# Two-layer transformer trunk: two attention mixers, convolutional gated MLPs and layer norms

A Trainium2 kernel in raw Bass, and a series of changes to it. Each change is traced through the code, then its result is given.

The kernel carries 256 tokens of width 2048 through two layers, each an attention mixer and a gated MLP with a residual and a layer norm after each. Weights stream in two-row-tile chunks through a four-slot ring: SP loads `raw`, ScalarE writes the high part `w_hi`, VectorE writes the remainder `w_lo`, and TensorE sums three products per k into PSUM banks. Semaphores such as `raw_in`, `high_ready`, `low_ready` and `chunks_used` pass a chunk from engine to engine, and `acc_free` returns an accumulator bank once it has been read. `residual` adds a bank pair into `res` and gathers `bn_stats` rows for `layer_norm`; in the last group before a norm, the right half of tile 1 finishes separately in `RIGHT_BANK`. Many dependencies inside one engine go through `Links`, which attaches an increment to an instruction and waits for it.

## The inputs

The reference program's inputs, by name, type and shape:

~~~text
x: float32 [1, 256, 2048]
a_w_qkv: float32 [1, 2048, 2560]
a_w_o: float32 [1, 2048, 2048]
a_sinks: float32 [1, 32]
rel_bias: float32 [32, 32]
b_w_qkvf: float32 [1, 2048, 6176]
b_f_bias: float32 [1, 32]
b_w_o: float32 [1, 2048, 2048]
ffn_w_up: float32 [2, 2048, 11264]
ffn_conv_w: float32 [2, 3, 11264]
ffn_conv_b: float32 [2, 11264]
ffn_w_down: float32 [2, 5632, 2048]
ln_g: float32 [2, 2, 2048]
ln_b: float32 [2, 2, 2048]
~~~

## The kernel

This version passes the check below. Parts that the changes do not touch are left out, as marked.

~~~python
import math
from contextlib import ExitStack
import concourse.bass as bass
from concourse import mybir
FP32 = mybir.dt.float32
F32R = mybir.dt.float32r
ALU = mybir.AluOpType
ACT = mybir.ActivationFunctionType
P = 128
D = 2048
SEQ = 256
MT = SEQ // P
PLACES = (48, 48, 48, 48)
PLACED = D // P * SEQ + 64
DEPTH = 2
HD = 64
HEADS = D // HD
KV_HEADS = 4
BUCKETS = 32
MAX_DIST = 128
D_FF = 5632
COLS = 512
KT = D // P
FT = D_FF // P
HG = 8
GROUPS = HEADS // HG
UP_PAIRS = D_FF // COLS
OUT_GROUPS = D // COLS
RING = 4
AHEAD = 3
LOW_AHEAD = 2
HALVED = 3
X_PIECES = [slice(0, 2 * P), slice(2 * P, COLS)] + [slice(i * COLS, (i + 1) * COLS) for i in range(1, D // COLS)]
ALPHA = (2 * DEPTH) ** 0.25
SCALE = HD ** -0.5
LN_EPS = 1e-5
DVE_FULL = (0, 1, 2, 4, 6)
FULLS = len(DVE_FULL)
MASKED = -3.0e38
SPAN = 3 * P
PAIRS = HG // 2
FIRST_PAIR = 2
KC = KT // 2
FC = FT // 2
CH_A_KV = 0
CH_A_Q = CH_A_KV + KC
CH_O = [CH_A_Q + GROUPS * KC]
CH_UP = [CH_O[0] + OUT_GROUPS * KC]
CH_DOWN = [CH_UP[0] + 2 * UP_PAIRS * KC]
CH_B = CH_DOWN[0] + OUT_GROUPS * FC
# ... lines 51 to 53 left out
CH_END = CH_DOWN[1] + OUT_GROUPS * FC
TURN_A_KV = 0
TURN_A_Q = (2, 0)
TURN_O = [tuple(t + GROUPS // 2 for t in TURN_A_Q)]
TURN_UP = [tuple(t + 2 for t in TURN_O[0])]
TURN_DOWN = [tuple(t + UP_PAIRS for t in TURN_UP[0])]
TURN_B = tuple(t + 2 for t in TURN_DOWN[0])
# ... lines 61 to 63 left out
LATE = KT - KT // GROUPS
OUT_DONE = 2 * KT - KT // GROUPS
WOVEN_OUT = [(i, k) for ks in (range(LATE), range(LATE, KT)) for i in range(2) for k in ks]
def bucket(dist):
    exact = BUCKETS // 2
    if dist < exact:
        return dist
    return min(BUCKETS - 1, exact + int(math.log(dist / exact) / math.log(MAX_DIST / exact) * (BUCKETS - exact)))
class Links:
    def __init__(self, eng, sem):
        self.eng, self.sem, self.base, self.n = eng, sem, 0, 0
    def link(self, ins):
        ins.then_inc(self.sem, 1)
        self.n += 1
        self.eng.wait_ge(self.sem, self.base + self.n)
    def enter(self, i, per):
        self.start, self.per = self.n + (self.base if isinstance(self.base, int) else 0), per
        self.base, self.n = i * per + self.start, 0
    def leave(self, turns):
        assert self.n == self.per, (self.n, self.per)
        self.base, self.n = self.start + turns * self.per, 0
def trunk(nc, x, a_w_qkv, a_w_o, a_sinks, rel_bias, b_w_qkvf, b_f_bias, b_w_o,
          ffn_w_up, ffn_conv_w, ffn_conv_b, ffn_w_down, ln_g, ln_b, out):
    ctx = ExitStack()
    with ctx:
        def sb(name, shape, dt=FP32, where=ctx):
            return where.enter_context(nc.sbuf_tensor(name, shape, dt))
        def sem(name):
            return ctx.enter_context(nc.semaphore(name))
# ... lines 93 to 159 left out
        ps = ctx.enter_context(nc.psum_tensor("ps", [P, 8, COLS], FP32))
        S_BANK, O_BANK, PT_BANK, X_BANK = 4, 6, 7, 4
        RIGHT_BANK = X_BANK + 1
        FIRST_BANK, AGAIN_BANK = X_BANK + 3, X_BANK + 2
        rel_dram = nc.dram_tensor("rel_by_distance", (HEADS, SPAN), FP32).ap()
        cum_dram = nc.dram_tensor("minus_cumulated_decay", (HEADS, SEQ), FP32).ap()
# ... lines 166 to 249 left out
        def k_tiles(w):
            return w.rearrange("(k p) n -> p k n", p=P)
        def bank(s, m):
            return ps[:, 2 * s + m, :]
        half_rows = [slice(0, HD), slice(HD, P)]
        def backwards(src):
            return src.rearrange("p (b t) -> p b t", t=P)[:, :, ::-1]
        def shift_bank(t):
            return X_BANK + (t + 1) % 4
        def wait_free(eng, s, turns):
            for m in range(MT):
                eng.wait_ge(acc_free[s][m], turns)
        @block.sync
        def _(sp):
            def load_input(i):
                sp.dma_start(res[:, :, X_PIECES[i]], x[0].rearrange("(m p) d -> p m d", p=P)[:, :, X_PIECES[i]]).then_inc(res_in[i], 16)
            def load_chunk(w, col, b4, loc, c):
                if not (isinstance(b4, int) and 4 * b4 + loc < RING):
                    sp.wait_ge(low_ready, b4 * 4 + (loc - RING + 1))
                sp.dma_start(raw[:, loc % RING], w[:, 2 * c:2 * c + 2, bass.ds(col, COLS)]).then_inc(raw_in[loc % RING], 16)
            def load_group(w, col, b4, loc0, chunks):
                for c in range(chunks):
                    load_chunk(w, col, b4, loc0 + c, c)
# ... lines 273 to 301 left out
            for i in range(OUT_GROUPS):
                cols = slice(i * COLS, (i + 1) * COLS)
                sp.wait_ge(fin_ready, 2 * i + 1)
                sp.dma_start(ov[:, 0, cols], res[:, 0, cols]).then_inc(out_done, 16)
            sp.wait_ge(out_done, 16 * MT * OUT_GROUPS)
        @block.gpsimd
        def _(gp):
# ... lines 309 to 313 left out
            gp.dma_start(sinks[:, 0, :], a_sinks[0:1, :].to_broadcast([P, HEADS])).then_inc(gp_in, 16)
            gp.dma_start(relT[:, :], rel_bias.rearrange("b h -> h b"), allow_slow_non_contiguous=True).then_inc(gp_in, 16)
            gp.dma_start(cg[0:2 * FT, :, :].rearrange("p m (a b) -> p (m a) b", b=P)[:, 0:3, :],
                          ffn_conv_w[0].rearrange("w (t p) -> t w p", p=P)).then_inc(par_in, 16)
# ... lines 318 to 334 left out
            for n in range(GROUPS):
# ... lines 336 to 338 left out
                for lo, hi, at in ((P, SPAN, 0), (0, P, P)):
                    gp.dma_start(bias[:, :, lo:hi], bass.AP(rel_dram.tensor, off + at, [[1, P], [SPAN, HG], [1, hi - lo]])).then_inc(gp_in, 16)
                gp.wait_ge(gp_in, n * 32 + 64)
                gp.sem_inc(bias_ready, 1)
            gp_loads = 32 + 32 * GROUPS
            def scale_piece(l, s, count, i, loads):
                row_g, row_b = ln_g[l, s:s + 1, :], ln_b[l, s:s + 1, :]
                cols = slice(i * COLS, (i + 1) * COLS)
                gp.dma_start(lnp[:, 0, :], row_g[:, cols].to_broadcast([P, COLS])).then_inc(gp_in, 16)
                gp.dma_start(lnp[:, 1, :], row_b[:, cols].to_broadcast([P, COLS])).then_inc(gp_in, 16)
                gp.wait_ge(xt_low, KC * (count + 2))
                gp.wait_ge(gp_in, loads)
# ... lines 351 to 357 left out
            def first_conv_weights(l):
                for h in range(2):
                    wait_free(gp, h, TURN_UP[l][h])
                    gp.tensor_copy(cw[:, h], convcol[:, l, :, h * FT:h * FT + 4]).then_inc(cw_ready, 1)
            def conv_weights(l, n):
                for h in range(2):
                    wait_free(gp, h, n + TURN_UP[l][h])
                    gp.tensor_copy(cw[:, h], convcol[:, l, :, bass.ds(n * 4 + h * FT, 4)]).then_inc(cw_ready, 1)
            def pairs(l, count, loads):
                for i in range(OUT_GROUPS):
                    conv_weights(l, i + 1)
                    scale_piece(l, 0, count, i, i * 32 + (loads + 32))
                with gp.Fori(OUT_GROUPS + 1, UP_PAIRS) as n:
                    conv_weights(l, n)
                return loads + 32 * OUT_GROUPS
            gp.wait_ge(par_ready, 5)
            first_conv_weights(0)
            gp_loads = pairs(0, 0, gp_loads)
            gp.wait_ge(chunks_used, CH_B)
            gp.dma_start(wf[:, :, :], k_tiles(b_w_qkvf[0])[:, :, 3 * D:3 * D + HEADS]).then_inc(wf_in, 16)
            gp.dma_start(fbc[:, :], b_f_bias.rearrange("a h -> h a"), allow_slow_non_contiguous=True).then_inc(wf_in, 16)
            gp.wait_ge(xt_low, KC * 3)
            gp.wait_ge(cum_ready, 1)
# ... lines 381 to 384 left out
            for n in range(GROUPS):
                gp.wait_ge(scores_used, n * HG + GROUPS * HG)
                off = n * (HG * SEQ)
                gp.dma_start(bias[:, :, P:SPAN], bass.AP(cum_dram.tensor, off, [[0, P], [SEQ, HG], [1, 2 * P]])).then_inc(gp_in, 16)
                gp.dma_start(bias[:, :, 0:P], bass.AP(cum_dram.tensor, off, [[0, P], [SEQ, HG], [1, P]])).then_inc(gp_in, 16)
                gp.wait_ge(gp_in, n * 64 + (gp_loads + 32))
                def add_query(a, m):
                    return gp.tensor_tensor(bias[:, :, a:a + P], bias[:, :, a:a + P],
                                            cumq[:, m, bass.ds(n * HG, HG)].unsqueeze(2).to_broadcast([P, HG, P]), ALU.add)
# ... lines 394 to 404 left out
            pairs(1, 2, gp_loads)
            gp.wait_ge(chunks_used, CH_DOWN[1])
            gp.dma_start(gain[:, :], ln_g[1, 1:2, :].to_broadcast([P, D])).then_inc(full_in, 16)
            gp.memset(coef[:, :, :], 0.0)
            own.link(gp.memset(rows[:, :], 0.0))
            for row, src in ((0, ln_g), (32, ln_g), (96, ln_b)):
                gp.dma_start(rows[row:row + 1, :], src[1, 1:2, :]).then_inc(rows_in, 16)
            gp.memset(coef[:, :, 96:97], 1.0).then_inc(coef_ready, 1)
        @block.scalar
        def _(act):
            own = Links(act, act_own)
            def load_table(func):
                own.link(act.activation(warm[:, :], ident[:, 0:1], func))
# ... lines 418 to 422 left out
            def split_half(c, a):
                if c == 0 and a == 0:
                    act.wait_ge(raw_half_in, 16)
                else:
                    act.wait_ge(raw_in[c], 16)
                act.activation(w_hi[:, c, a], raw[:, c, a], ACT.Copy).then_inc(high_ready if a else half_high, 1)
            def split(b4, loc):
                if isinstance(b4, int) and 4 * b4 + loc >= CH_END:
# ... lines 431 to 436 left out
                if not (isinstance(b4, int) and 4 * b4 + loc < RING):
                    act.wait_ge(chunks_used, b4 * 4 + (loc - RING + 1))
                act.activation(w_hi[:, loc % RING], raw[:, loc % RING], ACT.Copy).then_inc(high_ready, 1)
            def slots(b4, loc0, nk=KT):
                for k in range(nk):
                    if k == nk - 2:
                        split(b4, loc0 + k // 2 + AHEAD)
                    yield k
                    if k % 2 == 0 and k != nk - 2:
                        split(b4, loc0 + k // 2 + AHEAD)
            def split_run(b4, loc0, count):
                while loc0 % 4 and count:
                    split(b4, loc0)
                    loc0, count = loc0 + 1, count - 1
                if count >= 8:
                    with act.Fori(0, count // 4) as i:
                        for c in range(4):
                            split(i + (b4 + loc0 // 4), c)
                    loc0, count = loc0 + count // 4 * 4, count % 4
                for c in range(count):
                    split(b4, loc0 + c)
# ... lines 458 to 483 left out
            def q_copy(s):
                act.activation(qT[:, 0:2, :].rearrange("p a (m t) -> p (a m) t", t=P), backwards(bank(s, 0)), ACT.Copy, scale=SCALE)\
                   .then_inc(acc_free[s][0], 1)
            def turned_copy(dst, s, scale=1.0):
                act.activation(dst[:, 0:2, :], bank(s, 0).rearrange("p (a t) -> p a t", a=2), ACT.Copy, scale=scale)\
                   .then_inc(acc_free[s][0], 1)
# ... lines 490 to 500 left out
            def spread_sums(q, quads):
                act.wait_ge(rden_ready, quads + (q + 1))
                act.wait_ge(oT_turned, quads)
                act.activation(rden_by_row[:, q, :].rearrange("p (j d) -> p j d", d=HD),
                               rden[:, q, :].unsqueeze(2).to_broadcast([P, MT * 4, HD]), ACT.Copy).then_inc(rden_spread, 1)
            def out_high(q, quads, kt, reverse):
                act.wait_ge(oT_ready, quads + (q + 1))
                src = oT[:, q].rearrange("p a t -> p (a t)")
                act.activation(oh[:, bass.ds(kt + 2 * q, 2), :].rearrange("p a (m t) -> p (a m) t", t=P),
                               backwards(src) if reverse else src.rearrange("p (a t) -> p a t", t=P), ACT.Copy).then_inc(oT_high, 1)
# ... lines 511 to 522 left out
            def layer_norm(xi):
                act.wait_ge(var_ready, xi)
                act.activation(sd[:, :], var[:, :], ACT.Sqrt).then_inc(sd_ready, 1)
            def normalise(i):
                cols = slice(i * 2 * P, (i + 1) * 2 * P)
                act.activation(res[:, 0, cols], res[:, 0, cols], ACT.Identity, scale=rstd[:, 2, 0:1],
                               bias=nmr[:, 0:1]).then_inc(z0_ready, 1)
# ... lines 530 to 540 left out
            def mixer_a():
# ... lines 542 to 544 left out
                for k in slots(CH_A_Q // 4, 0):
                    if k == 0:
                        act.wait_ge(chunks_used, CH_A_Q)
                        act.activation(vv[:, 0, 0:KV_HEADS * HD], bank(0, 0)[:, KV_HEADS * HD:], ACT.Copy)
                        both = tok[:, 0, :].rearrange("p (h c d) -> p h c d", c=2, d=HD)
# ... lines 550 to 555 left out
                def turn(n, b4, nk=KT):
                    act.wait_ge(chunks_used, CH_A_Q + n * KC)
                    q_copy(n % 2)
                    for k in slots(b4, 0, nk):
                        attention_slot(k, (n - 1) * HG, (n - 1) * 2, (n - 1) * 4, True)
# ... lines 561 to 563 left out
            def mixer_b():
                def turn(n, b4, first=False, nk=KT):
                    if not first:
                        load_table(ACT.Exp)
                        act.wait_ge(pv_done, n * HG + (GROUPS - 1) * HG)
                        act.wait_ge(chunks_used, n * (3 * KC) + CH_B)
                        act.activation(vv[:, 1, :], bank(0, 1), ACT.Copy).then_inc(acc_free[0][1], 1)
                    for k in slots(b4, 0, nk):
# ... lines 572 to 579 left out
                    if nk > KT:
                        return
                    act.wait_ge(chunks_used, n * (3 * KC) + (CH_B + KC))
                    turned_copy(qT, 0, SCALE)
                    for k in slots(b4, KC):
# ... lines 585 to 587 left out
                        if first and k == 7:
                            act.wait_ge(decay_u, 1)
                            act.activation(fs[4][:, :], fs[3][:, :], ACT.Ln).then_inc(decay_ln, 1)
                    act.wait_ge(chunks_used, n * (3 * KC) + (CH_B + 2 * KC))
                    turned_copy(kT, 1)
                    for k in slots(b4, 2 * KC):
# ... lines 594 to 600 left out
            def conv(dst, h, l, n, j0, wait_sem, wait_val):
                if j0 == 0:
                    act.wait_ge(chunks_used, n * (2 * KC) + (CH_UP[l] + (h + 1) * KC))
                    act.wait_ge(cw_ready, n * 2 + (l * 2 * UP_PAIRS + h + 1))
                    act.wait_ge(wait_sem, wait_val)
# ... lines 606 to 608 left out
            def up_finish(k, l, n):
                if k in (1, 3):
                    conv(cu, 1, l, n, k - 1, hid_low, n + l * UP_PAIRS)
                if k == 9:
                    act.wait_ge(prod_ready, n + (l * UP_PAIRS + 1))
                    act.activation(hid_h[:, bass.ds(n * 4, 4), :], cu[:, :, :], ACT.Copy).then_inc(hid_high, 1)
            def mlp(l):
                def turn(n, b4, first=False):
                    for k in slots(b4, 0):
                        if first:
# ... lines 619 to 639 left out
                for i in range(2):
                    cols = slice(i * D // 2, (i + 1) * D // 2)
                    act.activation(rows_hi[:, cols], rows[:, cols], ACT.Copy).then_inc(rows_high, 1)
                    split_run(b4, (i + 1) * FC + AHEAD, FC)
                split_run(b4, 3 * FC + AHEAD, FC - AHEAD)
# ... lines 645 to 667 left out
            for i in range(OUT_GROUPS):
                cols = slice(i * COLS, (i + 1) * COLS)
                act.wait_ge(fin_ready, 2 * i + 2)
                act.dma_start(ov[:, 1, cols], res[:, 1, cols]).then_inc(out_done, 16)
        @block.vector
        def _(dve):
            own = Links(dve, dve_own)
            def split(b4, loc):
# ... lines 676 to 682 left out
                if not (isinstance(b4, int) and 4 * b4 + loc < RING):
                    dve.wait_ge(chunks_used, b4 * 4 + (loc - RING + 1))
                s = loc % RING
                dve.tensor_tensor(w_lo[:, s], raw[:, s], w_hi[:, s].bitcast(FP32), ALU.subtract).then_inc(low_ready, 1)
            def split_half(c, a):
                if a:
# ... lines 689 to 691 left out
                dve.tensor_tensor(w_lo[:, c, a], raw[:, c, a], w_hi[:, c, a].bitcast(FP32), ALU.subtract)\
                   .then_inc(low_ready if a else half_low, 1)
            def slots(b4, loc0, nk=KT, after_norm=False):
                for k in range(nk):
                    if k == nk - 2 and not after_norm:
# ... lines 697 to 700 left out
            def split_run(b4, loc0, count):
                while loc0 % 4 and count:
                    split(b4, loc0)
                    loc0, count = loc0 + 1, count - 1
                if count >= 8:
                    with dve.Fori(0, count // 4) as i:
                        for c in range(4):
                            split(i + (b4 + loc0 // 4), c)
                    loc0, count = loc0 + count // 4 * 4, count % 4
                for c in range(count):
                    split(b4, loc0 + c)
# ... lines 712 to 729 left out
            def full_tile(l, s, k, b):
                return dve.tensor_scalar(cg[:, k % 4, :], ps[:, b, (k % 2) * SEQ:(k % 2 + 1) * SEQ],
                                         lncol[:, 0, l, s, k:k + 1], lncol[:, 1, l, s, k:k + 1], ALU.mult, ALU.add)
# ... lines 733 to 740 left out
            def xt_full_tiles(xi, l, s, g):
                if g >= 2:
                    dve.wait_ge(xt_low, KC * xi + g - 1)
                dve.wait_ge(xt_turned, KC * xi + g + 1)
                full_tile(l, s, 2 * g, X_BANK + g % 4)
                full_tile(l, s, 2 * g + 1, X_BANK + g % 4).then_inc(xt_full, 1)
# ... lines 747 to 753 left out
            def q_copy(s):
                dve.tensor_scalar(qT[:, 2:4, :].rearrange("p a (m t) -> p (a m) t", t=P), backwards(bank(s, 1)), SCALE, None, ALU.mult)\
                   .then_inc(acc_free[s][1], 1)
            def turned_copy(dst, s, scale=None):
                src = bank(s, 1).rearrange("p (a t) -> p a t", a=2)
                if scale is None:
                    dve.tensor_copy(dst[:, 2:4, :], src).then_inc(acc_free[s][1], 1)
                else:
                    dve.tensor_scalar(dst[:, 2:4, :], src, scale, None, ALU.mult).then_inc(acc_free[s][1], 1)
# ... lines 763 to 777 left out
            def copy_probs(j, hc):
                dve.wait_ge(probsT_turned, hc + (j + 1))
                if j >= 4:
                    dve.wait_ge(pv_done, hc + 2 * (j // 2 - 1))
                dve.tensor_copy(probT[:, j % 4, :], ps[:, PT_BANK, 0:SPAN]).then_inc(probsT_ready, 1)
# ... lines 783 to 789 left out
            def out_copy(q, hc, quads):
                dve.wait_ge(oT_low, quads)
                dve.wait_ge(pv_done, hc + 4 * (q + 1))
                dve.tensor_copy(oT[:, q], ps[:, O_BANK, :].rearrange("p (a t) -> p a t", t=SEQ)).then_inc(o_ready, 1)
            def out_norm(q, quads):
                dve.wait_ge(oT_turned, quads + (q + 1))
                dve.wait_ge(o_ready, quads + (q + 1))
                dve.tensor_tensor(oT[:, q], ps[:, S_BANK + q, :].rearrange("p (a t) -> p a t", t=SEQ), oT[:, q],
                                  ALU.mult).then_inc(oT_ready, 1)
# ... lines 799 to 806 left out
                if k in range(FIRST_PAIR, FIRST_PAIR + 2 * PAIRS + 1, 2):
                    i = (k - FIRST_PAIR) // 2
                    for c in range(2):
                        if i >= 1:
                            copy_probs(2 * (i - 1) + c, hc)
                    for c in range(2):
                        if i < PAIRS:
                            reduce_scores(2 * i + c, hc, group, sink)
                if k == 9:
                    one_over_sums(0, hc, sink)
                    out_copy(0, hc, quads)
                if k == 11:
                    one_over_sums(1, hc, sink)
                if k == 13:
                    out_norm(0, quads)
                    out_copy(1, hc, quads)
                    out_norm(1, quads)
                if k == 14:
                    out_low(0, quads, kt, sink)
                if k == 15:
                    out_low(1, quads, kt, sink)
            def residual(s, turn, used, n, pieces, tile0=0):
                if pieces:
                    dve.wait_ge(res_ready, pieces)
                cols = bass.ds(n * COLS, COLS)
                for m in range(MT):
                    if tile0:
                        dve.wait_ge(last_left if m else last_tile0, tile0)
                    else:
                        dve.wait_ge(chunks_used, used)
                    dve.scalar_tensor_tensor(res[:, m, cols], res[:, m, cols], ALPHA, bank(s, m), ALU.mult, ALU.add)\
                       .then_inc(acc_free[s][m], 1)
                    dve.wait_ge(acc_free[s][m], turn + 1)
                    if m == 0:
                        last = dve.bn_stats(stats[:, 0, bass.ds(n, 1), :].rearrange("p a b -> p (a b)"), res[:, 0, cols])
                        if tile0:
                            own.link(last)
                            last = dve.bn_aggr(mv[:, 0, :], stats[:, 0, 0:OUT_GROUPS, :].rearrange("p a b -> p (a b)"))
                    for half in range(2 if m == 1 else 0):
                        part = bass.ds(n * COLS + half * SEQ, SEQ)
                        if tile0 and half == 1:
                            dve.wait_ge(chunks_used, used)
                            dve.tensor_tensor(res[:, 1, part], res[:, 1, part], ps[:, RIGHT_BANK, 0:SEQ], ALU.add).then_inc(last_whole, 1)
                            dve.wait_ge(last_whole, tile0)
                        last = dve.bn_stats(stats[:, 1, bass.ds(n * 2 + half, 1), :].rearrange("p a b -> p (a b)"), res[:, 1, part])
                        if half == 0:
                            own.link(last)
                return last
            def out_residual(l, n):
                s = (n + 1) % 2
                used = CH_O[l] + (OUT_DONE // 2 if n == 0 else (n + 1) * KC)
                return residual(s, TURN_O[l][s] + n // 2, used, n, 8 * l, 2 * l + 1 if n == OUT_GROUPS - 1 else 0)
            def out_projection(l):
                for n in range(2, OUT_GROUPS):
                    out_residual(l, n - 1)
                    for k in slots(CH_O[l] // 4, n * KC):
                        pass
                return out_residual(l, OUT_GROUPS - 1)
            def layer_norm(xi, last):
                own.link(last)
                own.link(dve.bn_aggr(mv[:, 1, :], stats[:, 1, :, :].rearrange("p a b -> p (a b)")))
                dve.tensor_scalar(var[:, :], mv[:, :, 1], LN_EPS, None, ALU.add).then_inc(var_ready, 1)
                dve.wait_ge(sd_ready, xi)
                own.link(dve.reciprocal(rstd[:, 0, :], sd[:, :]))
                own.link(dve.scalar_tensor_tensor(rstd[:, 1, :], rstd[:, 0, :], -0.5, rstd[:, 0, :], ALU.mult, ALU.mult))
                own.link(dve.tensor_tensor(rstd[:, 1, :], rstd[:, 1, :], var[:, :], ALU.mult))
                own.link(dve.scalar_tensor_tensor(rstd[:, 2, :], rstd[:, 1, :], 1.5, rstd[:, 0, :], ALU.add, ALU.mult))
                dve.scalar_tensor_tensor(nmr[:, :], mv[:, :, 0], -1.0, rstd[:, 2, :], ALU.mult, ALU.mult).then_inc(norm_ready, 1)
                dve.wait_ge(norm_ready, xi)
            def normalise(i):
                cols = slice(i * 2 * P, (i + 1) * 2 * P)
                dve.tensor_scalar(res[:, 1, cols], res[:, 1, cols], rstd[:, 2, 1:2], nmr[:, 1:2], ALU.mult, ALU.add)\
                   .then_inc(z1_ready, 1)
            def norm_and_first(xi, l, s, last):
                layer_norm(xi, last)
                for i in range(2):
                    normalise(i)
                xt_evacuate(xi, l, s, 0)
                normalise(2)
                normalise(3)
# ... lines 887 to 893 left out
            def mixer_a():
# ... lines 895 to 897 left out
                for k in slots(CH_A_Q // 4, 0):
                    if k == 0:
                        dve.wait_ge(chunks_used, CH_A_Q)
                        dve.tensor_copy(vv[:, 1, 0:KV_HEADS * HD], bank(0, 1)[:, KV_HEADS * HD:])
                        both = tok[:, 1, :].rearrange("p (h c d) -> p h c d", c=2, d=HD)
# ... lines 903 to 914 left out
                def turn(n, b4, nk=KT):
                    dve.wait_ge(chunks_used, CH_A_Q + n * KC)
                    q_copy(n % 2)
                    for k in slots(b4, 0, nk):
# ... lines 919 to 924 left out
            def decay(k):
# ... lines 926 to 932 left out
                if k == 5:
                    dve.wait_ge(decay_exp, 1)
                    dve.tensor_scalar(u[:, :], e[:, :], 1.0, None, ALU.add).then_inc(decay_u, 1)
                    dve.wait_ge(decay_u, 1)
                    own.link(dve.tensor_scalar(d[:, :], u[:, :], -1.0, None, ALU.add))
# ... lines 938 to 951 left out
            def mixer_b():
                def turn(n, b4, first=False, nk=KT):
                    if not first:
                        dve.wait_ge(pv_done, n * HG + (GROUPS - 1) * HG)
# ... lines 956 to 967 left out
                    if nk > KT:
                        return
                    dve.wait_ge(chunks_used, n * (3 * KC) + (CH_B + KC))
                    turned_copy(qT, 0, SCALE)
                    for k in slots(b4, KC):
                        if first:
                            decay(k)
                    dve.wait_ge(chunks_used, n * (3 * KC) + (CH_B + 2 * KC))
                    turned_copy(kT, 1)
                    for k in slots(b4, 2 * KC):
# ... lines 978 to 996 left out
            def up_finish(k, l, n):
                if k in (3, 5):
                    conv(cu, 1, l, n, k - 3)
                if k == 7:
                    wait_free(dve, 1, n + (TURN_UP[l][1] + 1))
                    dve.wait_ge(silu_done, n + (l * UP_PAIRS + 1))
                    dve.tensor_tensor(cu[:, :, :], cu[:, :, :], cg[:, :, :], ALU.mult).then_inc(prod_ready, 1)
                if k == 11:
                    dve.wait_ge(hid_high, n + (l * UP_PAIRS + 1))
                    at = bass.ds(n * 4, 4)
                    dve.tensor_tensor(hid_l[:, at, :], cu[:, :, :], hid_h[:, at, :].bitcast(FP32), ALU.subtract).then_inc(hid_low, 1)
            def gains(n):
                dve.wait_ge(full_in, 16)
                cols = slice(n * COLS, (n + 1) * COLS)
                for m in range(MT):
                    last = dve.tensor_tensor(res[:, m, cols], res[:, m, cols], gain[:, cols], ALU.mult)
                return last
            def mlp(l):
                def turn(n, b4, first=False):
                    for k in slots(b4, 0, after_norm=first):
                        if first:
                            xt_next(1 + 2 * l, l, 0, k)
                        else:
                            up_finish(k, l, n - 1)
                    for k in slots(b4, KC):
                        if k in (3, 5):
                            conv(cg, 0, l, n, k - 3)
                turn(0, CH_UP[l] // 4, first=True)
                with dve.Fori(0, UP_PAIRS - 1) as i:
                    own.enter(i, 4)
                    turn(i + 1, i * (2 * KC // 4) + (CH_UP[l] + 2 * KC) // 4)
                    own.leave(UP_PAIRS - 1)
                b4, (t0, t1) = CH_DOWN[l] // 4, TURN_DOWN[l]
                pieces = 4 if l == 0 else 12
                for k in slots(b4, 0, KT):
                    up_finish(k, l, UP_PAIRS - 1)
                split_run(b4, KC + LOW_AHEAD, FC - KC)
                for n in range(1, OUT_GROUPS):
                    last = residual((n - 1) % 2, (t0, t1)[(n - 1) % 2] + (n - 1) // 2, CH_DOWN[l] + n * FC, n - 1, pieces)
                    if l == DEPTH - 1:
                        own.link(last)
                    if l < DEPTH - 1:
                        split_run(b4, n * FC + LOW_AHEAD, FC)
                        continue
                    split_run(b4, n * FC + LOW_AHEAD, 4)
                    gains(n - 1)
                    split_run(b4, n * FC + LOW_AHEAD + 4, 4)
                    if n <= 2:
                        cols = slice((n - 1) * D // 2, n * D // 2)
                        dve.wait_ge(rows_high, n)
                        dve.tensor_tensor(rows_lo[:, cols], rows[:, cols], rows_hi[:, cols].bitcast(FP32), ALU.subtract).then_inc(rows_low, 1)
                    split_run(b4, n * FC + LOW_AHEAD + 8, FC - 8 - (LOW_AHEAD if n == OUT_GROUPS - 1 else 0))
                n = OUT_GROUPS
                return residual((n - 1) % 2, (t0, t1)[(n - 1) % 2] + (n - 1) // 2, CH_DOWN[l] + n * FC, n - 1, pieces, 2 * l + 2)
            dve.wait_ge(x0_high, 1)
            dve.tensor_tensor(xls[0][:, 0, :], ps[:, FIRST_BANK, 0:SEQ], xhs[0][:, 0, :].bitcast(FP32), ALU.subtract).then_inc(x0_low, 1)
            split_half(0, 0)
            dve.wait_ge(xt_high, 1)
            dve.tensor_tensor(xls[0][:, 1, :], ps[:, X_BANK, SEQ:2 * SEQ], xhs[0][:, 1, :].bitcast(FP32), ALU.subtract).then_inc(xt_low, 1)
            split_half(0, 1)
            xt_evacuate(0, 0, 0, 1)
            for c in range(1, LOW_AHEAD):
                split(0, c)
            mixer_a()
            for l in range(DEPTH):
                if l == 1:
                    mixer_b()
                norm_and_first(1 + 2 * l, l, 0, out_projection(l))
                last = mlp(l)
                if l == 0:
                    norm_and_first(2, 0, 1, last)
            layer_norm(4, last)
            dve.wait_ge(coef_ready, 1)
            own.link(dve.tensor_copy(coef[:, :, 0].bitcast(F32R), nmr[:, :]))
            dve.tensor_tensor(coef[:, :, 32].bitcast(F32R), nmr[:, :], coef[:, :, 0], ALU.subtract).then_inc(coef_ready, 1)
            own.link(gains(OUT_GROUPS - 1))
            for i in range(OUT_GROUPS):
                cols = slice(i * COLS, (i + 1) * COLS)
                for m in range(MT):
                    t = MT * i + m
                    dve.wait_ge(shift_ready, t + 1)
                    dve.scalar_tensor_tensor(res[:, m, cols], res[:, m, cols], rstd[:, 2, m:m + 1], ps[:, shift_bank(t), :],
                                             ALU.mult, ALU.add).then_inc(fin_ready, 1)
        @block.tensor
        def _(pe):
            def product(s, turn, k, nk, lh, ll, slot, tile0=None, tiles=range(MT), right_ends=None):
                for m in tiles:
                    if k == 0:
                        pe.wait_ge(acc_free[s][m], turn)
                    rows = slice(m * P, (m + 1) * P)
                    o = bank(s, m)
                    pe.matmul(o, lh[:, k, rows], w_lo[:, slot, k % 2, :], start=(k == 0), stop=False)
                    pe.matmul(o, ll[:, k, rows], w_hi[:, slot, k % 2, :], start=False, stop=False)
                    last = pe.matmul(o, lh[:, k, rows], w_hi[:, slot, k % 2, :], start=False, stop=(k == nk - 1 or m == 1 and k == right_ends))
                    if k == nk - 1 and m == 0 and tile0:
                        last.then_inc(tile0, 1)
                return last
            def half_product(o, half, k, start, stop, lh, ll, slot):
                cols = slice(half * SEQ, (half + 1) * SEQ)
                rows = slice(P, 2 * P)
                pe.matmul(o, lh[:, k, rows], w_lo[:, slot, k % 2, cols], start=start, stop=False, skip_group_check=True)
                pe.matmul(o, ll[:, k, rows], w_hi[:, slot, k % 2, cols], start=False, stop=False, skip_group_check=True)
                return pe.matmul(o, lh[:, k, rows], w_hi[:, slot, k % 2, cols], start=False, stop=stop, skip_group_check=True)
            layer = [0]
            def turned_product(s, turn, k, slot):
                xh, xl = xhs[layer[0]], xls[layer[0]]
                for j in range(4):
                    if k == 0 and j % 2 == 0:
                        pe.wait_ge(acc_free[s][j // 2], turn)
                    cols = slice(j * P, (j + 1) * P)
                    o = ps[:, 2 * s + j // 2, (j % 2) * SEQ:(j % 2 + 1) * SEQ]
                    pe.matmul(o, w_lo[:, slot, k % 2, cols], xh[:, k, :], start=(k == 0 and j % 2 == 0), stop=False,
                              skip_group_check=True)
                    pe.matmul(o, w_hi[:, slot, k % 2, cols], xl[:, k, :], start=False, stop=False, skip_group_check=True)
                    last = pe.matmul(o, w_hi[:, slot, k % 2, cols], xh[:, k, :], start=False, stop=(k == KT - 1),
                                     skip_group_check=True)
                return last
            def turned_first(s, turn, slot, xi):
                xh, xl = xhs[xi], xls[xi]
                def parts(w, xs, start=False):
                    for j in range(4):
                        if start and j % 2 == 0:
                            pe.wait_ge(acc_free[s][j // 2], turn)
                        pe.matmul(ps[:, 2 * s + j // 2, (j % 2) * SEQ:(j % 2 + 1) * SEQ], w[:, slot, 0, j * P:(j + 1) * P],
                                  xs[:, 0, :], start=start and j % 2 == 0, stop=False, skip_group_check=True)
                pe.wait_ge(first_high, xi)
                parts(w_lo, xh, True)
                parts(w_hi, xh)
                pe.wait_ge(first_low, xi)
                parts(w_hi, xl)
            def turned_group(s, turn, b4, loc0, before=None, xi=0):
                for k in range(KT):
                    loc = loc0 + k // 2
                    if k % 2 == 0:
                        if before:
                            before(k // 2)
# ... lines 1133 to 1138 left out
                    if k % 2 == 1:
                        last.then_inc(chunks_used, 1)
                    yield k
            def group(s, turn, b4, loc0, lh, ll, nk=KT, before=None, tile0=None):
                for k in range(nk):
                    loc = loc0 + k // 2
# ... lines 1145 to 1148 left out
                    if tile0 is last_tile0 and k >= nk - 4:
                        if k == nk - 1:
# ... lines 1151 to 1155 left out
                            for kk in range(nk - 4, nk):
                                last = half_product(ps[:, RIGHT_BANK, 0:SEQ], 1, kk, kk == nk - 4, kk == nk - 1, lh, ll, (loc0 + kk // 2) % RING)
                            last.then_inc(chunks_used, 2)
                    else:
                        last = product(s, turn, k, nk, lh, ll, loc % RING, tile0,
                                       right_ends=nk - 5 if tile0 is last_tile0 else None)
                        if k % 2 == 1:
                            last.then_inc(chunks_used, 1)
                    yield k
            def keep_clock(us, b=X_BANK + 3):
                for _ in range(round(us / 0.427)):
                    pe.matmul(ps[:, b, 0:2 * P], ident[:, :], ident[:, :].unsqueeze(1).to_broadcast([P, 2, P]),
                              start=True, stop=True)
            def narrow_product():
                xh = xhs[layer[0]]
                pe.matmul(ps[0:32, X_BANK + 3, 0:SEQ], xh[:, 0, 0:32], xh[:, 0, :], start=True, stop=True)
# ... lines 1172 to 1208 left out
            def first_group():
# ... lines 1210 to 1214 left out
                for k in range(KT):
# ... lines 1216 to 1223 left out
                    if k % 2 == 1:
                        last.then_inc(chunks_used, 1)
                    if k == 0:
                        xt_turn(0, 1)
# ... lines 1228 to 1306 left out
            def out_pair(l):
                for slot, (i, k) in enumerate(WOVEN_OUT):
# ... lines 1309 to 1313 left out
                    if slot % 2 == 0:
                        pe.wait_ge(low_ready, CH_O[l] + slot // 2 + 1)
                    last = product(s, TURN_O[l][s], k, KT, oh, ol, (slot // 2) % RING)
                    if slot % 2 == 1:
                        last.then_inc(chunks_used, 1)
                    yield slot
            def mixer_a():
# ... lines 1321 to 1334 left out
                def woven(k, n):
                    def first_waits():
                        wait_free(pe, n % 2, TURN_A_Q[n % 2] + (n + 1) // 2)
                        wait_free(pe, 0, TURN_A_KV + 2)
                    attention_slot(k, (n - 1) * HG, (n - 1) * 2, n - 1, first_waits)
# ... lines 1340 to 1344 left out
            def mixer_b():
# ... lines 1346 to 1348 left out
                def woven(k, n):
                    def first_waits():
                        wait_free(pe, 1, n + t1)
                        wait_free(pe, 0, n * 2 + t0)
                    attention_slot(k, (n + (GROUPS - 1)) * HG, (n + (GROUPS - 1)) * 2, None, first_waits)
                def turn(n, b4, first=False):
                    for k in turned_group(0, n * 2 + t0, b4, 0, before=x_ready(2) if first else None, xi=2 if first else 0):
                        if first:
# ... lines 1357 to 1383 left out
            def out_projection(l):
                for i in range(2, OUT_GROUPS):
                    for k in group((i + 1) % 2, TURN_O[l][(i + 1) % 2] + 1, CH_O[l] // 4, i * KC, oh, ol,
                                   tile0=last_tile0 if i == OUT_GROUPS - 1 else None):
                        pass
            def mlp(l):
                t0, t1 = TURN_UP[l]
                layer[0] = 1 + 2 * l
                def turn(n, b4, first=False):
                    for k in turned_group(0, n + t0, b4, 0, before=x_ready(1 + 2 * l) if first else None,
                                          xi=1 + 2 * l if first else 0):
# ... lines 1395 to 1403 left out
                for n in range(OUT_GROUPS // 2):
                    for i in range(2):
                        for k in group(i, n + TURN_DOWN[l][i], CH_DOWN[l] // 4, (2 * n + i) * FC, hid_h, hid_l, FT,
                                       tile0=last_tile0 if 2 * n + i == OUT_GROUPS - 1 else None,
                                       before=lambda c: pe.wait_ge(hid_low, UP_PAIRS * (l + 1) - (1 if c < FC - 2 else 0))
                                       if c in (0, FC - 2) else None):
                            pass
# ... lines 1411 to 1424 left out
            for t in range(MT * OUT_GROUPS):
# ... lines 1426 to 1430 left out
                pe.matmul(o, mine, rows_lo[:, cols], start=True, stop=False)
                pe.matmul(o, mine, rows_hi[:, cols], start=False, stop=True).then_inc(shift_ready, 1)
_INS = ['x', 'a_w_qkv', 'a_w_o', 'a_sinks', 'rel_bias', 'b_w_qkvf', 'b_f_bias', 'b_w_o',
        'ffn_w_up', 'ffn_conv_w', 'ffn_conv_b', 'ffn_w_down', 'ln_g', 'ln_b']
_OUTS = [((1, 256, 2048), 'float32')]
def kernel(**inputs):
# ... lines 1437 to 1442 left out
    for name in _INS:
        a = _np.ascontiguousarray(inputs[name])
        arrays[f"in_{name}_dram"] = a
        args.append(nc.dram_tensor(f"in_{name}_dram", a.shape, _mybir.dt.from_np(a.dtype), kind="ExternalInput").ap())
    for i, (shape, dtype) in enumerate(_OUTS):
        dt = _mybir.dt.from_np(_np.dtype(dtype))
        args.append(nc.dram_tensor(f"out_{i}_dram", shape, dt, kind="ExternalOutput").ap())
# ... lines 1450 to 1454 left out
~~~

## The check

Each version is built for the chip and then run in the instruction-level simulator with its race detector on. The run must end, and the outputs must be finite and agree with the reference within bounds. A version can fail by a data race (a PSUM bank conflict among them), a semaphore race, a deadlock, NaN or inf, wrong values, a read of memory that it has not written, or a refusal by the build. The simulator fills memory that was never written with NaN and refuses most reads of bytes that still belong to an earlier tile.

## Change 1, to the kernel above

~~~diff
--- before.py
+++ after.py
@@ -849,8 +849,6 @@
                             dve.tensor_tensor(res[:, 1, part], res[:, 1, part], ps[:, RIGHT_BANK, 0:SEQ], ALU.add).then_inc(last_whole, 1)
                             dve.wait_ge(last_whole, tile0)
                         last = dve.bn_stats(stats[:, 1, bass.ds(n * 2 + half, 1), :].rearrange("p a b -> p (a b)"), res[:, 1, part])
-                        if half == 0:
-                            own.link(last)
                 return last
             def out_residual(l, n):
                 s = (n + 1) % 2
@@ -1032,9 +1030,7 @@
                     up_finish(k, l, UP_PAIRS - 1)
                 split_run(b4, KC + LOW_AHEAD, FC - KC)
                 for n in range(1, OUT_GROUPS):
-                    last = residual((n - 1) % 2, (t0, t1)[(n - 1) % 2] + (n - 1) // 2, CH_DOWN[l] + n * FC, n - 1, pieces)
-                    if l == DEPTH - 1:
-                        own.link(last)
+                    residual((n - 1) % 2, (t0, t1)[(n - 1) % 2] + (n - 1) // 2, CH_DOWN[l] + n * FC, n - 1, pieces)
                     if l < DEPTH - 1:
                         split_run(b4, n * FC + LOW_AHEAD, FC)
                         continue
@@ -1094,9 +1090,9 @@
             def half_product(o, half, k, start, stop, lh, ll, slot):
                 cols = slice(half * SEQ, (half + 1) * SEQ)
                 rows = slice(P, 2 * P)
-                pe.matmul(o, lh[:, k, rows], w_lo[:, slot, k % 2, cols], start=start, stop=False, skip_group_check=True)
-                pe.matmul(o, ll[:, k, rows], w_hi[:, slot, k % 2, cols], start=False, stop=False, skip_group_check=True)
-                return pe.matmul(o, lh[:, k, rows], w_hi[:, slot, k % 2, cols], start=False, stop=stop, skip_group_check=True)
+                pe.matmul(o, lh[:, k, rows], w_lo[:, slot, k % 2, cols], start=start, stop=not half, skip_group_check=True)
+                pe.matmul(o, ll[:, k, rows], w_hi[:, slot, k % 2, cols], start=False, stop=not half, skip_group_check=True)
+                return pe.matmul(o, lh[:, k, rows], w_hi[:, slot, k % 2, cols], start=False, stop=stop or not half, skip_group_check=True)
             layer = [0]
             def turned_product(s, turn, k, slot):
                 xh, xl = xhs[layer[0]], xls[layer[0]]
~~~

The change removes the own.link after the half == 0 bn_stats in residual and the last layer's own.link on residual's result in mlp, and sets stop=True on every half == 0 matmul in half_product. Two things are to be checked: whether the unlinked bn_stats are finished with stats and res before bn_aggr and gains touch them, and whether the left-half sum keeps accumulating across matmuls marked stop.

In `mlp(1)` at n = 1, `residual` handles group 0. For m = 1 it executes `dve.wait_ge(acc_free[s][m], turn + 1)`, met by the `scalar_tensor_tensor`; tile 0's `bn_stats`, queued ahead of that, is covered too. Two `bn_stats` then read `res[:, 1, 0:256]` and `res[:, 1, 256:512]`. With both links gone, neither carries an increment.

`split_run(b4, n * FC + LOW_AHEAD, 4)` splits chunks 24 to 27. Its furthest `chunks_used` wait is CH_DOWN[1] + 24, which reports chunks up to 23, all split before `residual`. `gains(0)` waits for `full_in`, a GpSimd DMA, then multiplies into `res[:, m, 0:512]`. For m = 1 it overwrites columns that the half == 0 `bn_stats` reads, unordered by a semaphore: a race on `res`. The FIFO queue and the instructions between give no wait that the detector counts, so its rule is broken. `stats` is safe, because `layer_norm` links `last` before `bn_aggr`.

In `half_product` the `start` flags, which clear written-bits, are unchanged, and `last_mm` acts like no flag, so the left sum accumulates.

Verdict: it fails with a data race.

Result: the version failed with a data race.

~~~text
RaceCondition: Single-core race (core 0)
WRITE(res) without proper synchronization with prior op READ(res) which is DVE instruction #1740, but this WRITE is only synchronized with DVE instructions through #1739.
Prior Instruction I-5851 : DVE BNStats wait:S[acc_free01]>=41 out=[dt.float32@stats_set+48:[[96, 128], [1, 6]]] in=[dt.float32@res_set+2048:[[4096, 128], [1, 256]]] 
Current Instruction I-5867 : DVE TensorTensor out=[dt.float32@res_set+2048:[[4096, 128], [1, 512]]] in=[dt.float32@res_set+2048:[[4096, 128], [1, 512]], dt.float32@gain_set:[[2048, 128], [1, 512]]] op=AluOpType.mult 
~~~

## Change 2, to the kernel above

~~~diff
--- before.py
+++ after.py
@@ -1094,9 +1094,9 @@
             def half_product(o, half, k, start, stop, lh, ll, slot):
                 cols = slice(half * SEQ, (half + 1) * SEQ)
                 rows = slice(P, 2 * P)
-                pe.matmul(o, lh[:, k, rows], w_lo[:, slot, k % 2, cols], start=start, stop=False, skip_group_check=True)
-                pe.matmul(o, ll[:, k, rows], w_hi[:, slot, k % 2, cols], start=False, stop=False, skip_group_check=True)
-                return pe.matmul(o, lh[:, k, rows], w_hi[:, slot, k % 2, cols], start=False, stop=stop, skip_group_check=True)
+                pe.matmul(o, lh[:, k, rows], w_lo[:, slot, k % 2, cols], start=start, stop=not half, skip_group_check=True)
+                pe.matmul(o, ll[:, k, rows], w_hi[:, slot, k % 2, cols], start=False, stop=not half, skip_group_check=True)
+                return pe.matmul(o, lh[:, k, rows], w_hi[:, slot, k % 2, cols], start=False, stop=stop or not half, skip_group_check=True)
             layer = [0]
             def turned_product(s, turn, k, slot):
                 xh, xl = xhs[layer[0]], xls[layer[0]]
~~~

The change makes half_product pass stop=True on all three matmuls whenever half is 0, and leaves the flags for half 1 as they were. Two things are to be checked: whether the left-half sum in bank(s, 1) keeps accumulating across matmuls marked stop, and whether residual reads that bank only after last_left reports its final matmul.

For half 1, `not half` is False and `stop or not half` is `stop`, so only half 0 differs. Its `start` arguments, operands and order stay as printed. `start` becomes `first_mm`, which clears written-bits; `stop` becomes `last_mm`, which the Trainium skill's PSUM page says behaves as 0x0, the bits staying set until the next `first_mm` on that bank and quadrant. `product` already marks tile 1 stopped at `right_ends`, nk - 5. The right half's start at `kk == nk - 4` lands in `RIGHT_BANK`, bank 5, while `bank(s, 1)` is bank 1 or bank 3 in the last groups. The left sum therefore keeps adding.

For m = 1 `residual` waits for `last_left` at `tile0`, 2l + 1 or 2l + 2, before `scalar_tensor_tensor` reads `bank(s, m)`. `half_product` still returns its third matmul, the instruction that can carry an increment, and matmuls complete in program order, so an increment on the final one covers all before it. The right half is read after `chunks_used` reaches `used`, raised by `last.then_inc(chunks_used, 2)`. Both reads stay ordered.

Verdict: it passes the check.

Result: the version passed the check.

## Change 3, to the kernel above

~~~diff
--- before.py
+++ after.py
@@ -849,8 +849,6 @@
                             dve.tensor_tensor(res[:, 1, part], res[:, 1, part], ps[:, RIGHT_BANK, 0:SEQ], ALU.add).then_inc(last_whole, 1)
                             dve.wait_ge(last_whole, tile0)
                         last = dve.bn_stats(stats[:, 1, bass.ds(n * 2 + half, 1), :].rearrange("p a b -> p (a b)"), res[:, 1, part])
-                        if half == 0:
-                            own.link(last)
                 return last
             def out_residual(l, n):
                 s = (n + 1) % 2
~~~

The change removes the own.link that followed the half == 0 bn_stats of the second row tile in residual, so DVE issues its next instruction without that wait. Two things are to be checked: whether the half == 0 row of stats[:, 1] is complete when layer_norm's bn_aggr reads it, and whether own's remaining wait values match its increments, including across own.enter(i, 4) in mlp.

For group n the first `bn_stats` of tile 1 reads columns 512n to 512n + 255 and writes row 2n of `stats[:, 1]`; the second reads the next 256 and writes row 2n + 1. `residual` returns the second as `last`, and `layer_norm` opens with `own.link(last)`. The Trainium skill's PSUM page calls VectorE's queue strict FIFO, so the completion of that last instruction covers the earlier ones, rows 0 to 7. In the last layer, `own.link(last)` in `mlp` likewise covers both reads before `gains(n - 1)` rewrites the 512 columns. Row 2n is complete at every use.

`Links.link` attaches one increment, adds one to `self.n` and waits for `self.base + self.n`. A removed call lowers increments and later waits equally, and `enter` takes `start` from the same count. The loop body is `turn`, which runs `slots`, `up_finish` and `conv` and not `residual`. Four links per trip remain, `leave` asserts that, and ten trips advance the base by 40. Waits and increments match.

Verdict: it passes the check.

Result: the version passed the check.

## Change 4, on top of change 2

~~~diff
--- before.py
+++ after.py
@@ -849,8 +849,6 @@
                             dve.tensor_tensor(res[:, 1, part], res[:, 1, part], ps[:, RIGHT_BANK, 0:SEQ], ALU.add).then_inc(last_whole, 1)
                             dve.wait_ge(last_whole, tile0)
                         last = dve.bn_stats(stats[:, 1, bass.ds(n * 2 + half, 1), :].rearrange("p a b -> p (a b)"), res[:, 1, part])
-                        if half == 0:
-                            own.link(last)
                 return last
             def out_residual(l, n):
                 s = (n + 1) % 2
~~~

On top of the altered stop flags in half_product, the change removes the own.link after the half == 0 bn_stats in residual. Two things are to be checked: whether the following RIGHT_BANK addition and second bn_stats touch no bytes of res or stats that the first bn_stats still uses, and whether layer_norm's wait before bn_aggr covers the rows of stats[:, 1] from both halves.

The half == 0 `bn_stats` reads columns 512n to 512n + 255 of `res[:, 1]` and writes row 2n of `stats[:, 1]`. In the last group n is 3, so these are columns 1536 to 1791 and row 6. The `RIGHT_BANK` addition reads and writes `res[:, 1, part]` with half = 1, columns 1792 to 2047, and the second `bn_stats` reads those and writes row 7. The addition increments `last_whole` and DVE waits for `tile0` before that read; four such residuals use values 1 to 4. The byte ranges are disjoint, and the one real dependency, addition to second `bn_stats`, keeps its wait.

`residual` returns the half == 1 `bn_stats`, and `layer_norm` runs `own.link(last)` on it before `bn_aggr` takes `stats[:, 1, :, :]`. VectorE's queue is strict FIFO, so that wait also covers row 6 and rows 0 to 5 of the earlier groups. In the last layer, `mlp` keeps `own.link(last)` ahead of `gains(n - 1)`, so both halves are read before their columns are multiplied. Every row is written and every read finished in time.

Verdict: it passes the check.

Result: the version passed the check.
